# A change to a kernel

A Trainium2 kernel in Tile. Each change is traced through the code before it is run; then its result is given, and at the end why.

## The inputs

From the reference program:

~~~python
D_MODEL = 1024
BATCH = 1
SEQ = 256
DEPTH = 2
N_MEM = 256
NSA_HEADS = 8
NSA_KV_GROUPS = 2
NSA_HEAD_DIM = 64
NSA_CMP_LEN = 32
NSA_CMP_STRIDE = 16
NSA_CMP_HIDDEN = 256
NSA_SEL_LEN = 64
NSA_SEL_TOPK = 16
NSA_WINDOW = 512
NSA_Q_BLOCK = 64
NSA_Q_W = NSA_HEADS * NSA_HEAD_DIM
NSA_KV_W = NSA_KV_GROUPS * NSA_HEAD_DIM
RWKV_HEADS = 4
RWKV_HEAD_DIM = 64
RWKV_W = RWKV_HEADS * RWKV_HEAD_DIM
RWKV_DECAY_RANK = 64
RWKV_ICLR_RANK = 64
RWKV_GATE_RANK = 128
RWKV_LN_EPS = 64e-5
RWKV_SPLIT_SIZES = (RWKV_W, RWKV_W, RWKV_W, RWKV_DECAY_RANK, RWKV_ICLR_RANK, RWKV_GATE_RANK)
RWKV_SHIFT_W = 3 * RWKV_W + RWKV_DECAY_RANK + RWKV_ICLR_RANK + RWKV_GATE_RANK
S5_GROUPS = 16
S5_GROUP_WIDTH = 16
S5_STATE = 64
S5_W = S5_GROUPS * S5_GROUP_WIDTH
XA_HEADS = 4
XA_HEAD_DIM = 64
XA_W = XA_HEADS * XA_HEAD_DIM
D_FF = -(-8 * D_MODEL // (3 * 256)) * 256
IN_SPLIT_SIZES = (NSA_Q_W, 6 * NSA_KV_W, 3 * NSA_HEADS, RWKV_SHIFT_W, S5_W, 3 * D_MODEL)
ROPE_THETA = 10000.0
~~~

The reference program's inputs, by name, type and shape:

~~~text
x: float32 [1, 256, 1024]
mem: float32 [1, 256, 1024]
norm_gains: float32 [2, 6, 1024]
mem_norm: float32 [2, 1024]
w_in: float32 [2, 1024, 5656]
nsa_cmp_pos_k: float32 [2, 32, 64]
nsa_cmp_pos_v: float32 [2, 32, 64]
nsa_ck_w1: float32 [2, 2048, 256]
nsa_ck_w2: float32 [2, 256, 64]
nsa_cv_w1: float32 [2, 2048, 256]
nsa_cv_w2: float32 [2, 256, 64]
rwkv_mu: float32 [2, 1024]
rwkv_w0: float32 [2, 256]
rwkv_w2: float32 [2, 64, 256]
rwkv_a0: float32 [2, 256]
rwkv_a2: float32 [2, 64, 256]
rwkv_g2: float32 [2, 128, 256]
rwkv_k_k: float32 [2, 256]
rwkv_k_a: float32 [2, 256]
rwkv_r_k: float32 [2, 4, 64]
rwkv_ln_w: float32 [2, 256]
rwkv_ln_b: float32 [2, 256]
s5_lam_re: float32 [2, 16, 64]
s5_lam_im: float32 [2, 16, 64]
s5_log_dt: float32 [2, 16]
s5_b_re: float32 [2, 16, 64, 16]
s5_b_im: float32 [2, 16, 64, 16]
s5_c_re: float32 [2, 16, 16, 64]
s5_c_im: float32 [2, 16, 16, 64]
s5_d: float32 [2, 16, 16]
s5_w_glu: float32 [2, 256, 256]
w_up_nsa: float32 [2, 512, 1024]
w_up_rwkv: float32 [2, 256, 1024]
w_up_s5: float32 [2, 256, 1024]
w_out: float32 [2, 1024, 1024]
xa_w_q: float32 [2, 1024, 256]
xa_w_k: float32 [2, 1024, 256]
xa_w_v: float32 [2, 1024, 256]
xa_w_o: float32 [2, 256, 1024]
ffn_w_gate: float32 [2, 1024, 2816]
ffn_w_up: float32 [2, 1024, 2816]
ffn_w_down: float32 [2, 2816, 1024]
~~~

## The kernel

This version passes the check below. Parts that the changes do not touch are left out, as marked.

~~~python
import math
from contextlib import ExitStack
import numpy as np
import concourse.bass as bass
import concourse.tile as tile
from concourse import mybir
F = mybir.dt.float32
R = mybir.dt.float32r
I32 = mybir.dt.int32
AF = mybir.ActivationFunctionType
OP = mybir.AluOpType
AX = mybir.AxisListType
PSUM = bass.MemoryType.PSUM
L = 2
D = 1024
S = 256
P = 128
KT = D // P
DFF = 2816
NF = DFF // P
CDEC = math.exp(-0.5)
SCALE = 64 ** -0.5
NEG = -1e30
EPS = 1e-6
LN_EPS = 64e-5
CONST_COLS = {}
# ... lines 27 to 29 left out
    def add(name, a):
        a = np.asarray(a, np.float32).reshape(P, -1)
        CONST_COLS[name] = (sum(x.shape[1] for x in parts), a.shape[1])
        parts.append(a)
# ... lines 34 to 66 left out
def _cols(v):
    out = []
    for l in range(L):
        parts = []
        def add(name, a):
            COLS[name] = (sum(x.shape[1] for x in parts), a.shape[1])
            parts.append(a)
# ... lines 74 to 76 left out
        add("gm", col(v["mem_norm"][l]))
        add("mu", col(v["rwkv_mu"][l]))
        for n in ("w0", "a0", "k_k", "k_a", "ln_w", "ln_b"):
            add(n, col(v["rwkv_" + n][l]))
        add("r_k", col(v["rwkv_r_k"][l].reshape(-1)))
        add("lr", col(v["s5_lam_re"][l].reshape(-1)))
        add("li", col(v["s5_lam_im"][l].reshape(-1)))
        add("ldt", col(np.repeat(v["s5_log_dt"][l], 64)))
        add("s5d", col(v["s5_d"][l].reshape(-1)))
        add("posk", v["nsa_cmp_pos_k"][l].reshape(16, P).T)
        add("posv", v["nsa_cmp_pos_v"][l].reshape(16, P).T)
        out.append(np.concatenate(parts, 1))
    return np.ascontiguousarray(np.stack(out))
MATS = {}
def _mats(v):
    out = []
    for l in range(L):
        parts = []
        def add(name, a):
            a = a.reshape(P, -1)
            MATS[name] = (sum(x.shape[1] for x in parts), a.shape[1])
            parts.append(a)
        add("wa2", np.concatenate([v["rwkv_w2"][l], v["rwkv_a2"][l]], 0))
        add("g2", v["rwkv_g2"][l])
        add("ckw2", v["nsa_ck_w2"][l].reshape(2, P, 64).transpose(1, 0, 2))
        add("cvw2", v["nsa_cv_w2"][l].reshape(2, P, 64).transpose(1, 0, 2))
        for n in ("re", "im"):
            b = v["s5_b_" + n][l]
            B = np.zeros((4, 2, 16, 2, 2, 64), np.float32)
            C = np.zeros((2, 64, 8, 2, 16), np.float32)
            c = v["s5_c_" + n][l]
            for g in range(16):
                j, e = g // 2, g % 2
                B[j % 4, e, :, j // 4, e, :] = b[g].T
                C[e, :, j, e, :] = c[g].T
            add("B" + n, B.reshape(P, -1))
            add("C" + n, C.reshape(P, -1))
        add("glu", v["s5_w_glu"][l].reshape(2, P, 256).transpose(1, 0, 2))
        out.append(np.concatenate(parts, 1))
    return np.ascontiguousarray(np.stack(out))
def _ctiles(w):
    l, k, n = w.shape
    return w.reshape(l, k // P, P, n // P, P).transpose(0, 3, 2, 1, 4).reshape(l, n // P, P, k)
def _rows(w):
    l, k, n = w.shape
    return w.reshape(l, k // P, P, n).transpose(0, 2, 1, 3)
U = 1024
Z_ORDER = (6, 7, 2, 3, 0, 1, 4, 5, 8, 9)
KV2 = ((0, 3), (3, 6), (6, 8))
UNITS = {}
def _weights(v):
    parts = []
    def add(name, a):
        l, n, _, k = a.shape
        UNITS[name] = (sum(x.shape[1] for x in parts), n, k)
        if k < U:
            a = np.concatenate([a, np.zeros((l, n, P, U - k), a.dtype)], -1)
        parts.append(a)
    def rows(w, per):
        r = _rows(w)
        l, _, k, n = r.shape
# ... lines 138 to 145 stand in the diff
    add("kv2", r.reshape(L, P, 3, 840).transpose(0, 2, 1, 3))
    mg = _ctiles(w[:, :, o_mg:])
    add("mg", mg[:, 8:])
    un = v["w_up_nsa"].reshape(L, 2, 4, 64, D).transpose(0, 2, 1, 3, 4).reshape(L, 512, D)
    up = _ctiles(np.concatenate([un, v["w_up_rwkv"], v["w_up_s5"]], 1))
    add("up", np.stack([mg[:, :8], up], 2).reshape(L, 16, P, U))
# ... lines 152 to 160 stand in the diff
def layout(v):
    a = {"consts": CONSTS, "cols": _cols(v), "mats": _mats(v), "w": _weights(v)}
    a["x"] = v["x"].reshape(S, D)
    a["mem"] = v["mem"].reshape(S, D)
    a["gains"] = v["norm_gains"]
    a["w1"] = np.stack([_rows(v["nsa_ck_w1"]), _rows(v["nsa_cv_w1"])], 1)
    return {k: np.ascontiguousarray(x) for k, x in a.items()}
def body(tc, t, dbg):
    nc = tc.nc
    V, A, G, PE = nc.vector, nc.scalar, nc.gpsimd, nc.tensor
    V, A, G, PE = (WRAP(e) if WRAP else e for e in (V, A, G, PE))
    def phz(s):
        PHASE[0] = s
    ctx = ExitStack()
    const = ctx.enter_context(tc.tile_pool(name="const", bufs=1))
    wp = ctx.enter_context(tc.tile_pool(name="wp", bufs=2))
    ap = ctx.enter_context(tc.tile_pool(name="ap", bufs=1))
    pp = ctx.enter_context(tc.tile_pool(name="pp", bufs=1, space=PSUM))
    RAWS, AHEAD = 2, 3
    uid = [0]
    BUFS = {"tiny": 20, "b1": 8, "b2": 19, "b4": 6, "b8": 4}
    def nm(s):
        uid[0] += 1
        return f"{s}_{uid[0]}"
    def sb(shape, dt=F, tag=None, bufs=None):
        n = 1
        for s_ in shape[1:]:
            n *= s_
        if tag is None:
            for k_, w_ in (("tiny", 64), ("b1", 256), ("b2", 512), ("b4", 1024), ("b8", 2048)):
                if n <= w_:
                    tag = k_
                    break
            bufs = BUFS[tag]
        return ap.tile(list(shape), dt, tag=tag, name=nm(tag), bufs=bufs or 1)
    def ps(shape=(P, 512), tag="px", bufs=6, dt=F):
        return pp.tile(list(shape), dt, tag=tag, name=nm(tag), bufs=bufs)
    def dump(name, a):
        if name in dbg:
            nc.sync.dma_start(dbg[name], a)
    cst = const.tile([P, CONSTS.shape[1]], F, name="cst")
    nc.sync.dma_start(cst, t["consts"])
    C = {k_: cst[:, o:o + n] for k_, (o, n) in CONST_COLS.items()}
    ident = C["I"]
    def tr(out, in_):
        k = in_.shape[0]
        n = 1
        p0 = 0
        PE.transpose(out, in_, ident[:k, :k])
    def split(dst_h, dst_l, src):
        A.activation(dst_h, src, AF.Copy)
        V.tensor_sub(dst_l, src, dst_h.bitcast(F))
    def load_raw(src, n):
        raw = wp.tile([P, n], F, tag="raw", name=nm("raw"), bufs=RAWS)
        nc.sync.dma_start(raw, src)
        return raw
    class Weights:
        def __init__(self, order):
            self.todo = order
            self.ready = []
            self.raw = None
            self.n = 0
        def ahead(self, d):
            while self.n < len(self.todo) and len(self.ready) < d:
                l, u, k = self.todo[self.n]
                if self.raw is None:
                    two = self.n + 1 < len(self.todo) and self.todo[self.n + 1] == (l, u + 1, k)
                    raw = wp.tile([P, 2, U], F, tag="raw", name=nm("raw"), bufs=RAWS)
                    m = 2 if two else 1
                    nc.sync.dma_start(raw[:, :m, :k], t["w"][l, u:u + m, :, :k].rearrange("c p k -> p c k"))
                    src, self.raw = raw[:, 0, :k], raw[:, 1, :k] if two else None
                else:
                    src, self.raw = self.raw, None
                h = wp.tile([P, U], R, tag="wh", name=nm("wh"), bufs=AHEAD + 1)
                lo = wp.tile([P, U], R, tag="wl", name=nm("wl"), bufs=AHEAD + 1)
                split(h[:, :k], lo[:, :k], src)
                self.ready.append((h, lo))
# ... lines 238 to 243 left out
        def cols(self):
            return tuple(a.rearrange("p (a b) -> p a b", b=P) for a in self.get())
        def rows(self, per, n):
            h, lo = self.get()
            return [(h[:, q * n:(q + 1) * n], lo[:, q * n:(q + 1) * n]) for q in range(per)]
    def mm3(out, lh, ll, rh, rl, start, stop):
        PE.matmul(out, lh, rh, start=start, stop=False)
        PE.matmul(out, lh, rl, start=False, stop=False)
        PE.matmul(out, ll, rh, start=False, stop=stop)
    def wstat(out, w, xT, nk=KT, k0=0, start=True, stop=True):
        for k in range(nk):
            mm3(out, w[0][:, k0 + k, :], w[1][:, k0 + k, :], xT[0][:, k, :], xT[1][:, k, :],
                start and k == 0, stop and k == nk - 1)
    def rsqrt(h, n):
        i = sb([P, n], I32)
        V.tensor_scalar(i, h.bitcast(I32), 1, None, op0=OP.logical_shift_right)
        V.tensor_scalar(i, i, -1.0, -554214945.0, op0=OP.mult, op1=OP.add)
        y = i.bitcast(F)
        for it in range(3):
            q = sb([P, n])
            if n == 1:
                V.scalar_tensor_tensor(q, y, h, y, op0=OP.mult, op1=OP.mult)
            else:
                V.tensor_tensor(q, y, y, op=OP.mult)
                V.tensor_tensor(q, q, h, op=OP.mult)
            y2 = sb([P, n])
            V.scalar_tensor_tensor(y2, q, -1.5, y, op0=OP.add, op1=OP.mult)
            y = y2
        return y
    def rstd_of(sq, n=1, inv=1.0 / D, eps=EPS):
        h = sb([P, n])
        V.tensor_scalar(h, sq, 0.5 * inv, 0.5 * eps, op0=OP.mult, op1=OP.add)
        return rsqrt(h, n)
    def scaled(x):
        y = sb([P, D])
        a = sb([P, 1])
# ... lines 280 to 298 stand in the diff
            self.junk = sb([P, 512])
        def half(self, i, y):
            sl = slice(i * 512, (i + 1) * 512)
            A.activation(self.junk, y, AF.Square, accum_out=self.a[:, i:i + 1])
            V.tensor_mul(self.yg[:, sl], y, self.g[:, sl])
        def end(self):
            s1 = sb([P, 1])
            V.tensor_add(s1, self.a[:, 0:1], self.a[:, 1:2])
            r = rstd_of(s1)
            for i in range(2):
                sl = slice(i * 512, (i + 1) * 512)
                V.scalar_tensor_tensor(self.x[:, sl], self.yg[:, sl], r, self.x[:, sl], op0=OP.mult, op1=OP.add)
    def gain_row(l, n):
        g = sb([P, D])
        src = t["gains"][l, n]
        nc.scalar.dma_start(g, bass.AP(tensor=src.tensor, offset=src.offset, ap=[[0, P], [1, D]]))
        return g
    def gstt(out, a, sc, b, op0, op1):
        u = sb([P] + list(out.shape[1:]))
        G.tensor_scalar(u, a, sc, None, op0=op0)
        G.tensor_tensor(out, u, b, op=op1)
    def exp_small(x, n):
# ... lines 321 to 323 left out
        G.tensor_scalar(kf, xc, 1.4426950408889634, 12582912.0, op0=OP.mult, op1=OP.add)
# ... lines 325 to 335 left out
        ka, kb = k(), k()
        G.tensor_scalar(ka, kf, 0.5, 12582912.0, op0=OP.mult, op1=OP.add)
        G.tensor_scalar(ka, ka, -12582912.0, None, op0=OP.add)
        G.tensor_sub(kb, kf, ka)
        for z in (ka, kb):
# ... lines 341 to 344 left out
            G.tensor_mul(q2, q, i.bitcast(F))
            q = q2
        return q
    def params(l):
        cols = sb([P, t["cols"].shape[2]], F, "cols", 2)
        nc.scalar.dma_start(cols, t["cols"][l])
        mats = sb([P, t["mats"].shape[2]], F, "mats", 1)
        nc.scalar.dma_start(mats, t["mats"][l])
        c = {k_: cols[:, o:o + n] for k_, (o, n) in COLS.items()}
        m = {k_: mats[:, o:o + n] for k_, (o, n) in MATS.items()}
        return c, m
    def rwkv(st, c, m):
        half = sb([P, 8])
        V.tensor_scalar(half[:, 0:2], c["w0"], 0.5, None, op0=OP.mult)
        V.tensor_scalar(half[:, 2:4], c["a0"], 0.5, None, op0=OP.mult)
        V.tensor_scalar(half[:, 4:6], c["k_a"], 0.5, None, op0=OP.mult)
# ... lines 361 to 367 left out
        A.activation(sg, gl, AF.Tanh, scale=0.5)
        V.tensor_scalar(sg, sg, 1.0, 0.5, op0=OP.add, op1=OP.mult)
        yield
        pw, pa, pg = ps([P, 2, S]), ps([P, 2, S]), ps([P, 2, S])
# ... lines 372 to 385 left out
        V.tensor_scalar(sw, sw, 1.0, None, op0=OP.add)
# ... lines 387 to 395 left out
        A.activation(di, cs4, AF.Exp, scale=0.5 * CDEC)
# ... lines 397 to 413 left out
        rn = rsqrt(nv, 8)
        yield
        pt = ps([4, S])
# ... lines 417 to 424 left out
        kk = sb([P, 2, S])
# ... lines 426 to 432 left out
        ch = lambda a: a.rearrange("p j (c t) -> p j c t", t=64)
        V.scalar_tensor_tensor(ta, ta, 1.0, kk, op0=OP.add, op1=OP.mult)
# ... lines 435 to 461 left out
        def extra():
# ... lines 463 to 465 left out
            for src in (bt, kt_, v.rearrange("p j (c t) -> p j c t", t=64)):
                pt = ps([P, 2, 2, P])
# ... lines 468 to 494 left out
        for lv in range(6):
# ... lines 496 to 500 left out
            X = sb([P, 8, 64])
# ... lines 502 to 511 left out
            pq = ps([P, 2, 8, 32])
# ... lines 513 to 523 left out
        for _ in ex:
# ... lines 525 to 529 left out
        for cc in range(4):
# ... lines 531 to 536 left out
            rs = sb([P, 2, 64])
# ... lines 538 to 545 left out
            if cc < 3:
                pS = ps([P, 2, 64])
# ... lines 548 to 560 left out
            py = ps([P, 2, 64])
# ... lines 562 to 574 left out
        V.tensor_reduce(mn, ys, axis=AX.X, op=OP.add)
# ... lines 576 to 581 left out
        V.tensor_reduce(vr, y2, axis=AX.X, op=OP.add)
# ... lines 583 to 586 left out
        pt = ps([P, 2, S])
# ... lines 588 to 597 left out
        h, lo = sb([P, 2, S], R), sb([P, 2, S], R)
        split(h, lo, yo)
        st["yr"] = h, lo
    def s5_params(st, c, m):
# ... lines 602 to 608 left out
        th = tn()
        G.tensor_mul(th, c["li"], dt_)
        k = tn()
        G.tensor_scalar(k, th, 0.15915494309189535, 12582912.0, op0=OP.mult, op1=OP.add)
# ... lines 613 to 656 left out
        G.tensor_tensor(tmp, Ci, bcast(ci), op=OP.mult)
# ... lines 658 to 660 left out
        G.tensor_tensor(tmp, Cr, bcast(ci), op=OP.mult)
        G.tensor_tensor(tmp2, Ci, bcast(cr), op=OP.mult)
        gstt(CC[:, 2], tmp, -1.0, tmp2, op0=OP.mult, op1=OP.subtract)
        yield
        E0, W = sb([P, 2, 8, 32], F), sb([P, 2, 8, 8], F)
# ... lines 666 to 688 left out
        eng.tensor_tensor(u, x1, s_, op=OP.mult)
        eng.tensor_tensor(o0, o0, u, op=OP.subtract)
        eng.tensor_tensor(o1, x1, c_, op=OP.mult)
        eng.tensor_tensor(w, x0, s_, op=OP.mult)
        eng.tensor_tensor(o1, o1, w, op=OP.add)
    def s5(st, c, m):
# ... lines 695 to 697 left out
        def table(j):
            Ej = sb([P, 2, S])
            E0, W = E
# ... lines 701 to 708 left out
        u = st["u5"]
# ... lines 710 to 712 left out
        for j in range(8):
            q = slice(32 * (j % 4), 32 * (j % 4) + 32)
# ... lines 715 to 719 left out
            if j < 7:
                tables.append(table(j + 1))
# ... lines 722 to 729 left out
            mb = mag[:, j:j + 1].to_broadcast([P, S])
# ... lines 731 to 749 left out
        pg = ps([P, 2, S])
        glu = m["glu"].rearrange("p (k n) -> p k n", n=256)
        for J in range(2):
            for k in range(2):
                PE.matmul(pg[:, J], glu[:, k, J * P:(J + 1) * P], yg[:, k], start=k == 0, stop=k == 1)
        th = sb([P, 2, S])
        A.activation(th, pg, AF.Tanh, scale=0.25)
        V.scalar_tensor_tensor(th, th, 1.0, yg, op0=OP.add, op1=OP.mult)
        h, lo = sb([P, 2, S], R), sb([P, 2, S], R)
        A.activation(h, th, AF.Copy, scale=0.25)
        V.scalar_tensor_tensor(lo, th, 0.25, h.bitcast(F), op0=OP.mult, op1=OP.subtract)
        st["y5"] = h, lo
    def gelu2(x, shape):
        t1, t2 = sb(shape), sb(shape)
        A.activation(t1, x, AF.Square)
        V.tensor_scalar(t1, t1, 0.044715, 1.0, op0=OP.mult, op1=OP.add)
        V.tensor_mul(t1, t1, x)
        A.activation(t2, t1, AF.Tanh, scale=math.sqrt(2 / math.pi))
# ... lines 768 to 783 stand in the diff
                for wh, wl in W.rows(per, elems):
# ... lines 785 to 826 stand in the diff
                    V.tensor_copy(gt[g * 64:g * 64 + 64, 2 * i + cp].rearrange("p r b -> p (r b)"),
                                  ng[cp * 64:cp * 64 + 64, g * 12:g * 12 + 12])
        st["kr"], st["VS"], st["gt"] = kr, VS, gt
    def nsa(l, st, c, m):
        while "q" not in st:
            yield
        qu, qr = st["q"]
        qT, qrT = sb([P, 4, S]), sb([P, 4, S])
        for src, dst in ((qu, qT), (qr, qrT)):
            for r2 in range(2):
                pt = ps([P, 2, S])
                for rr in range(2):
                    for i in range(2):
                        tr(pt[:, rr, i * P:(i + 1) * P], src[i][:, 2 * r2 + rr].rearrange("p g d -> p (g d)"))
                A.activation(dst[:, 2 * r2:2 * r2 + 2], pt, AF.Copy)
                yield
        while "kvc" not in st:
# ... lines 844 to 846 left out
        for kv in range(2):
            pt = ps([P, S])
            for i in range(2):
                tr(pt[:, i * P:(i + 1) * P], kvc[i][:, kv])
# ... lines 851 to 853 left out
            for g in range(2):
                q = slice(g * 64, g * 64 + 64)
                T = sb([P, S])
                A.activation(T[0:64], pt[q], AF.Copy)
                V.tensor_copy(T[64:128, 0:255], pt[q, 1:256])
                src = bass.AP(tensor=T.tensor, offset=T.offset, ap=[T.ap[0], [2, 16], [16, 15]])
                V.tensor_tensor(FF[:, :, g, 0:15], src, pos[:, :, None].to_broadcast([P, 16, 15]), op=OP.add)
# ... lines 861 to 868 left out
        A.activation(H4.rearrange("p a b c -> p (a b c)"), ph_.rearrange("p a b -> p (a b)"), AF.Copy)
        yield
        phT = ps([P, 2, 2, 32])
        for kv in range(2):
            for ht in range(2):
                PE.matmul(phT[:, kv, ht], H4[:, kv, ht], C["I4"], start=True, stop=True)
# ... lines 875 to 896 left out
        kr, VS, gt = st["kr"], st["VS"], st["gt"]
        kT = sb([P, 2, S])
        pt = ps([P, 2, S])
# ... lines 900 to 904 left out
        pS = ps([P, 4, 4, 16])
        for ch in range(4):
# ... lines 907 to 913 left out
        mx = sb([P, 16])
        V.tensor_reduce(mx, Pc, axis=AX.X, op=OP.max)
        V.tensor_tensor(Pc, Pc, mx[:, :, None].to_broadcast([P, 16, 16]), op=OP.subtract)
        A.activation(Pc, Pc, AF.Exp)
        sm = sb([P, 16])
        V.tensor_reduce(sm, Pc, axis=AX.X, op=OP.add)
# ... lines 920 to 927 left out
        def scores(ch, br):
            nk = 64 * (ch + 1)
            PP = sb([P, 4, S])
            mx, sm = sb([P, 4]), sb([P, 4])
            for r2 in range(2):
                pS = ps([P, 2, S])
# ... lines 934 to 938 left out
                V.tensor_tensor(pS[:, :, nk - 64:nk], pS[:, :, nk - 64:nk],
                                C["cau"][:, None, :].to_broadcast([P, 2, 64]), op=OP.add)
                V.tensor_reduce(mx[:, 2 * r2:2 * r2 + 2], pS[:, :, 0:nk], axis=AX.X, op=OP.max)
                V.tensor_scalar(mx[:, 2 * r2:2 * r2 + 2], mx[:, 2 * r2:2 * r2 + 2], -SCALE, None, op0=OP.mult)
                for rr in range(2):
                    r = 2 * r2 + rr
                    A.activation(PP[:, r, 0:nk], pS[:, rr, 0:nk], AF.Exp, scale=SCALE, bias=mx[:, r:r + 1],
                                 accum_out=sm[:, r:r + 1])
            V.reciprocal(sm, sm)
            V.tensor_mul(sm, sm, gt[:, ch, :, 1 + br])
            for r in range(4):
                V.tensor_scalar(PP[:, r, 0:nk], PP[:, r, 0:nk], sm[:, r:r + 1], None, op0=OP.mult)
            return PP
        steps = [(ch, br) for ch in range(4) for br in range(2)]
# ... lines 953 to 955 left out
        py = None
        for n, (ch, br) in enumerate(steps):
# ... lines 958 to 960 left out
            nk = 64 * (ch + 1)
            nb = (nk + P - 1) // P
            if br == 0:
                pc_ = ps([16, 4, P])
                for r in range(4):
                    tr(pc_[:, r], Pc[:, ch * 4 + r])
                PcT = sb([16, 4, P])
                A.activation(PcT, pc_, AF.Copy)
            pTs = []
            for kb in range(nb):
                w = min(P, nk - kb * P)
                pt = ps([P, 4, P])
                for r in range(4):
                    tr(pt[0:w, r], PP[:, r, kb * P:kb * P + w])
                pT = sb([P, 4, P])
                if kb == 0:
                    A.activation(pT[0:w], pt[0:w], AF.Copy)
                else:
                    V.tensor_copy(pT[0:w], pt[0:w])
                pTs.append((w, pT))
            yield
            if br == 0:
                py = ps([P, 4, 64], tag="mm", bufs=2)
                for g in range(2):
                    q = slice(g * 64, g * 64 + 64)
                    PE.matmul(py[q], vc[0:15, q], PcT[0:15, :, q], start=True, stop=False)
            for kb, (w, pT) in enumerate(pTs):
                for g in range(2):
                    q = slice(g * 64, g * 64 + 64)
                    PE.matmul(py[q], VS[0:w, kb, br, q], pT[0:w, :, q], start=False, stop=br == 1 and kb == nb - 1)
            if br == 1:
                sl = slice(ch * 64, ch * 64 + 64)
                A.activation(y_h[:, :, sl], py, AF.Copy)
                V.tensor_sub(y_l[:, :, sl], py, y_h[:, :, sl].bitcast(F))
            yield
        st["yn"] = y_h, y_l
    order = []
    def units(l, *names):
        for n in names:
# ... lines 1000 to 1009 stand in the diff
    def drive(main, sides):
        sides = list(sides)
        live = True
        while live or sides:
            if live:
                live = next(main, "end") != "end"
            for s_ in list(sides):
                PHASE[0] = s_.__name__
# ... lines 1018 to 1024 stand in the diff
        omu = sb([P, 8])
        V.tensor_scalar(omu, c["mu"], -1.0, 1.0, op0=OP.mult, op1=OP.add)
        for n, i in enumerate(Z_ORDER):
            phz("z")
# ... lines 1029 to 1042 stand in the diff
        def gate(i):
            w = W.cols()
            pm = ps([P, S], tag="mm", bufs=2)
            for hf in range(2):
                phz("mg")
                wstat(pm, (w[0][:, 4 * hf:4 * hf + 4], w[1][:, 4 * hf:4 * hf + 4]),
# ... lines 1049 to 1055 stand in the diff
        st["mt"] = mh, ml
        for i in range(8):
            yield from gate(i)
            w = W.cols()
            acc = []
            for b, k0, nk, y in ((1, 4, 2, "yr"), (2, 6, 2, "y5"), (0, 0, 4, "yn")):
                while y not in st:
                    yield
                phz("up")
                pm = ps([P, S], tag="mm", bufs=2)
                wstat(pm, w, st[y], nk, k0)
                o = sb([P, S])
                V.scalar_tensor_tensor(o, th[8 * b + i], 1.0, pm, op0=OP.add, op1=OP.mult)
                acc.append(o)
            V.tensor_add(acc[0], acc[0], acc[1])
            V.tensor_add(acc[0], acc[0], acc[2])
            A.activation(mh[:, i], acc[0], AF.Copy, scale=0.5)
# ... lines 1073 to 1084 stand in the diff
            pm = ps([P, S], tag="mm", bufs=2)
            wstat(pm, W.cols(), mT)
            A.activation(kx[:, j], pm, AF.Copy)
        vx = sb([P, 2, S], F, "kvx", 2)
        pv = [ps(tag="mm", bufs=2) for _ in range(2)]
        k = 0
        for u in range(2):
            for wh, wl in W.rows(4, 256):
                for i in range(2):
                    sl = slice(i * P, (i + 1) * P)
                    mm3(pv[i][:, :256], mT[0][:, k, sl], mT[1][:, k, sl], wh, wl, k == 0, k == KT - 1)
                k += 1
        for i in range(2):
            A.activation(vx[:, i], pv[i][:, :256], AF.Copy)
        return kx, vx
    xt = []
    for i in range(2):
        x_ = sb([P, D], F, "x", 2)
        nc.sync.dma_start(x_, t["x"][i * P:(i + 1) * P])
        xt.append(x_)
    c, m = params(0)
# ... lines 1106 to 1114 stand in the diff
            mT = mem_norm(c)
        phz(f"wout_{l}")
# ... lines 1117 to 1221 stand in the diff
            st = {"nz": 0}
# ... lines 1223 to 1228 stand in the diff
        po = [Post(xt[i], g) for i in range(2)]
        LAST = 4
        held = []
        for k in range(NF):
            w = W.rows(1, D)[0]
            if k % 2 == 0:
                ah, al = sb([P, 2, S], R), sb([P, 2, S], R)
                split(ah, al, fa[k // 2])
            held.append((k, w, ah, al))
# ... lines 1238 to 1243 stand in the diff
                        for i in grp:
                            sl = slice(i * P, (i + 1) * P)
                            mm3(yps[i][hf], h_[:, k_ % 2, sl], l_[:, k_ % 2, sl], wh[:, cs_], wl[:, cs_],
                                k_ == 0, k_ == NF - 1)
# ... lines 1248 to 1261 stand in the diff
DEBUG = {}
WRAP = None
PHASE = [""]
def kernel(**inputs):
    import concourse.bacc as bacc
    from concourse.bass_utils import run_bass_kernel_spmd
    nc = bacc.Bacc("TRN2", target_bir_lowering=False, num_devices=1)
    arrays = layout({k: np.asarray(v) for k, v in inputs.items()})
    t = {k: nc.dram_tensor("in_" + k, a.shape, mybir.dt.from_np(a.dtype), kind="ExternalInput").ap()
         for k, a in arrays.items()}
    t["out"] = nc.dram_tensor("out_0_dram", (S, D), F, kind="ExternalOutput").ap()
    dbg = {k: nc.dram_tensor("dbg_" + k, s, F, kind="ExternalOutput").ap() for k, s in DEBUG.items()}
    with tile.TileContext(nc) as tc:
        body(tc, t, dbg)
    r = run_bass_kernel_spmd(nc, [{"in_" + k: a for k, a in arrays.items()}], core_ids=[0])
    return r.results[0]["out_0_dram"].reshape(1, S, D)
~~~

## The check

Each version is built for the chip and then run in the instruction-level simulator with its race detector on. The run must end, and the outputs must be finite and agree with the reference within bounds. A version can fail by a data race, a semaphore race, a deadlock, NaN or inf, wrong values, a read of memory that it has not written, or a refusal by the build. The simulator fills memory that was never written with NaN and refuses most reads of bytes that still belong to an earlier tile. Tile gives a tile its slot at its first write; tiles of one tag take their slots in the order in which the code first writes them, while other ready work may be reordered; a deadlock over slots is found when the kernel is built.

## Change 1, to the kernel above

~~~diff
--- before.py
+++ after.py
@@ -138,8 +138,8 @@
         return r.reshape(l, P, k // per, per * n).transpose(0, 2, 1, 3)
     w = v["w_in"]
     o_kv, o_ng, o_rw, o_s5, o_mg = 512, 1280, 1304, 2328, 2584
+    add("q", rows(w[:, :, :512], 2))
     add("rs", _ctiles(w[:, :, o_rw:o_mg])[:, list(Z_ORDER)])
-    add("q", rows(w[:, :, :512], 2))
     add("kv1", rows(w[:, :, 512:1024], 2))
     r = _rows(w[:, :, 1024:1304])
     r = np.concatenate([r, np.zeros((L, P, 1, 280), r.dtype)], 2)
@@ -152,9 +152,11 @@
     add("wo", np.concatenate([rows(v["w_out"][:, :, :512], 2), rows(v["w_out"][:, :, 512:], 2)], 1))
     add("xk", _ctiles(v["xa_w_k"]))
     add("xv", rows(v["xa_w_v"], 4))
-    add("xq", _ctiles(v["xa_w_q"]))
+    add("xq", rows(v["xa_w_q"], 4))
     add("xo", rows(v["xa_w_o"], 1))
-    add("gu", np.stack([_ctiles(v["ffn_w_gate"]), _ctiles(v["ffn_w_up"])], 2).reshape(L, 2 * NF, P, U))
+    fg, fu = v["ffn_w_gate"], v["ffn_w_up"]
+    add("guf", rows(np.concatenate([fg[:, :, :256], fu[:, :, :256]], 2), 2))
+    add("gu", np.stack([_ctiles(fg[:, :, 256:]), _ctiles(fu[:, :, 256:])], 2).reshape(L, 2 * NF - 4, P, U))
     add("wd", v["ffn_w_down"].reshape(L, NF, P, D))
     a = np.concatenate(parts, 1)
     return a
@@ -280,19 +282,35 @@
         A.activation(y, x, AF.Square, accum_out=a)
         V.tensor_scalar(y, x, rstd_of(a), None, op0=OP.mult)
         return y
-    def normT(xs, g):
-        h = sb([P, KT, S], R)
-        lo = sb([P, KT, S], R)
-        for k in range(0, KT, 2):
-            pt = ps([P, 2, S])
-            for kk in range(2):
-                for i in range(2):
-                    tr(pt[:, kk, i * P:(i + 1) * P], xs[i][:, (k + kk) * P:(k + kk + 1) * P])
-            for kk in range(2):
-                A.activation(h[:, k + kk, :], pt[:, kk, :], AF.Copy, scale=g[:, k + kk:k + kk + 1])
-                V.scalar_tensor_tensor(lo[:, k + kk, :], pt[:, kk, :], g[:, k + kk:k + kk + 1],
-                                       h[:, k + kk, :].bitcast(F), op0=OP.mult, op1=OP.subtract)
-        return h, lo
+    class NormT:
+        def __init__(self, g):
+            self.g = g
+            self.h, self.l = sb([P, KT, S], R), sb([P, KT, S], R)
+            self.hl = self.h, self.l
+            self.r = [None, None]
+        def tile(self, i, x):
+            sl = slice(i * P, (i + 1) * P)
+            g = self.g
+            for k in range(0, KT, 4):
+                pt = ps([P, 4, P])
+                for kk in range(4):
+                    tr(pt[:, kk], x[:, (k + kk) * P:(k + kk + 1) * P])
+                for kk in range(4):
+                    n = k + kk
+                    A.activation(self.h[:, n, sl], pt[:, kk], AF.Copy, scale=g[:, n:n + 1])
+                    V.scalar_tensor_tensor(self.l[:, n, sl], pt[:, kk], g[:, n:n + 1],
+                                           self.h[:, n, sl].bitcast(F), op0=OP.mult, op1=OP.subtract)
+        def stat(self, i, x):
+            a = sb([P, 1])
+            A.activation(sb([P, D]), x, AF.Square, accum_out=a)
+            self.r[i] = sb([P, 1], F, "rstd", 6)
+            V.tensor_copy(self.r[i], rstd_of(a))
+        def row(self):
+            pt = ps([P, S])
+            for i in range(2):
+                PE.matmul(pt[:, i * P:(i + 1) * P], self.r[i].to_broadcast([P, P]), ident, start=True, stop=True)
+            self.R = sb([P, S], F, "row", 1)
+            A.activation(self.R, pt, AF.Copy)
     class Post:
         def __init__(self, x, g):
             self.x, self.g, self.yg, self.a = x, g, sb([P, D]), sb([P, 2])
@@ -768,16 +786,37 @@
         o = sb(shape)
         V.scalar_tensor_tensor(o, t2, 1.0, x, op0=OP.add, op1=OP.mult)
         return o
-    def rope(src, n, cc, ss, view):
-        a, b = sb([P, n, 64]), sb([P, n, 64])
-        V.tensor_tensor(a, src, cc[:, None, :].to_broadcast([P, n, 64]), op=OP.mult)
-        V.tensor_tensor(b[:, :, 0:32], src[:, :, 32:64], ss[:, None, 0:32].to_broadcast([P, n, 32]), op=OP.mult)
-        V.tensor_tensor(b[:, :, 32:64], src[:, :, 0:32], ss[:, None, 32:64].to_broadcast([P, n, 32]), op=OP.mult)
-        V.tensor_tensor(view, a, b, op=OP.add)
-    def qkv(st, hT):
-        cc = C["cc"].rearrange("p (i d) -> p i d", i=2)
-        ss = C["ss"].rearrange("p (i d) -> p i d", i=2)
-        def rows(n, cnt, per, elems):
+    def rope(src, shape, cc, ss, view):
+        a, b = sb([P] + shape + [64]), sb([P] + shape + [64])
+        w = lambda t_, n: t_[(slice(None),) + (None,) * len(shape)].to_broadcast([P] + shape + [n])
+        G.tensor_tensor(a, src, w(cc, 64), op=OP.mult)
+        G.tensor_tensor(b[..., 0:32], src[..., 32:64], w(ss[:, 0:32], 32), op=OP.mult)
+        G.tensor_tensor(b[..., 32:64], src[..., 0:32], w(ss[:, 32:64], 32), op=OP.mult)
+        G.tensor_tensor(view, a, b, op=OP.add)
+    def rope_tables():
+        return (C[n].rearrange("p (i d) -> p i d", i=2) for n in ("cc", "ss"))
+    def q_part(st, nT):
+        cc, ss = rope_tables()
+        w = [x_ for u in range(4) for x_ in W.rows(2, 512)]
+        qu, qr = [], []
+        for i in range(2):
+            phz("qkv")
+            pq = ps(tag="mm", bufs=2)
+            sl = slice(i * P, (i + 1) * P)
+            for k in range(KT):
+                mm3(pq, nT.h[:, k, sl], nT.l[:, k, sl], *w[k], k == 0, k == KT - 1)
+            a, b = sb([P, 4, 2, 64]), sb([P, 4, 2, 64])
+            src = pq.rearrange("p (g r d) -> p g r d", g=2, d=64)
+            for g in range(2):
+                A.activation(a[:, :, g, :], src[:, g], AF.Copy, scale=nT.r[i])
+            rope(a, [4, 2], cc[:, i], ss[:, i], b)
+            qu.append(a)
+            qr.append(b)
+            yield
+        st["q"] = qu, qr
+    def kv_part(st, nT):
+        cc, ss = rope_tables()
+        def rows(cnt, per, elems):
             pq = [ps(tag="mm", bufs=2), ps(tag="mm", bufs=2)]
             k = 0
             for u in range(cnt):
@@ -785,42 +824,35 @@
                     if k < KT:
                         for i in range(2):
                             sl = slice(i * P, (i + 1) * P)
-                            mm3(pq[i][:, :elems], hT[0][:, k, sl], hT[1][:, k, sl], wh, wl, k == 0, k == KT - 1)
+                            mm3(pq[i][:, :elems], nT.h[:, k, sl], nT.l[:, k, sl], wh, wl, k == 0, k == KT - 1)
                     k += 1
                 yield pq
-        for pq in rows("q", 4, 2, 512):
-            yield
-        qu, qr = [], []
-        for i in range(2):
-            a, b = sb([P, 4, 2, 64]), sb([P, 4, 2, 64])
-            src = pq[i].rearrange("p (g r d) -> p g r d", g=2, d=64)
-            for g in range(2):
-                A.activation(a[:, :, g, :], src[:, g], AF.Copy)
-                rope(src[:, g], 4, cc[:, i], ss[:, i], b[:, :, g, :])
-            qu.append(a)
-            qr.append(b)
-        st["q"] = qu, qr
-        for pk in rows("kv1", 4, 2, 512):
+        for pk in rows(4, 2, 512):
             yield
         kvc, kr = [], []
         VS = sb([P, 2, 2, P])
         for i in range(2):
             a = sb([P, 2, P])
-            A.activation(a, pk[i][:, 0:256], AF.Copy)
+            A.activation(a, pk[i][:, 0:256], AF.Copy, scale=nT.r[i])
             kvc.append(a)
             b = sb([P, 2, 2, 64])
-            rope(pk[i][:, 256:384].rearrange("p (g d) -> p g d", d=64), 2, cc[:, i], ss[:, i], b[:, 0])
+            k_ = sb([P, 2, 64])
+            A.activation(k_, pk[i][:, 256:384], AF.Copy, scale=nT.r[i])
+            rope(k_, [2], cc[:, i], ss[:, i], b[:, 0])
             kr.append(b)
-            A.activation(VS[:, i, 0, :], pk[i][:, 384:512], AF.Copy)
+            A.activation(VS[:, i, 0, :], pk[i][:, 384:512], AF.Copy, scale=nT.r[i])
         st["kvc"] = kvc
-        for pk in rows("kv2", 3, 3, 280):
+        for pk in rows(3, 3, 280):
             yield
         gt = sb([P, 4, 4, 3])
         for i in range(2):
-            rope(pk[i][:, 0:128].rearrange("p (g d) -> p g d", d=64), 2, cc[:, i], ss[:, i], kr[i][:, 1])
-            A.activation(VS[:, i, 1, :], pk[i][:, 128:256], AF.Copy)
+            k_ = sb([P, 2, 64])
+            A.activation(k_, pk[i][:, 0:128], AF.Copy, scale=nT.r[i])
+            rope(k_, [2], cc[:, i], ss[:, i], kr[i][:, 1])
+            A.activation(VS[:, i, 1, :], pk[i][:, 128:256], AF.Copy, scale=nT.r[i])
             ng = sb([P, 24])
-            A.activation(ng, pk[i][:, 256:280], AF.Tanh, scale=0.5)
+            V.tensor_scalar(ng, pk[i][:, 256:280], nT.r[i], 0.5, op0=OP.mult, op1=OP.mult)
+            A.activation(ng, ng, AF.Tanh)
             V.tensor_scalar(ng, ng, 1.0, 0.5, op0=OP.add, op1=OP.mult)
             for g in range(2):
                 for cp in range(2):
@@ -1000,10 +1032,10 @@
             o, cnt, k = UNITS[n]
             order.extend((l, o + i, k) for i in range(cnt))
     for l in range(L):
-        units(l, "rs", "q", "kv1", "kv2", "mg", "up", "wo")
+        units(l, "q", "rs", "kv1", "kv2", "mg", "up", "wo")
         if l == 0:
             units(l, "xk", "xv")
-        units(l, "xq", "xo", "gu", "wd")
+        units(l, "xq", "xo", "guf", "gu", "wd")
         if l + 1 < L:
             units(l + 1, "xk", "xv")
     W = Weights(order)
@@ -1018,7 +1050,11 @@
                 if next(s_, "end") == "end":
                     sides.remove(s_)
             PHASE[0] = "main"
-    def mixer_main(l, st, hT, c):
+    def mixer_main(l, st, nT, c):
+        hT = nT.hl
+        yield from q_part(st, nT)
+        nT.row()
+        Rb = nT.R
         z = sb([P, 8, S])
         u5 = sb([P, 2, S])
         st["z"], st["u5"] = z, u5
@@ -1029,14 +1065,16 @@
             pm = ps([P, S], tag="mm", bufs=2)
             wstat(pm, W.cols(), hT)
             if i < 8:
-                A.activation(z[:, i], pm, AF.Copy, scale=omu[:, i:i + 1])
-                V.scalar_tensor_tensor(z[:, i, 1:], pm[:, 0:S - 1], c["mu"][:, i:i + 1], z[:, i, 1:],
+                zr = sb([P, S])
+                V.tensor_mul(zr, pm, Rb)
+                A.activation(z[:, i], zr, AF.Copy, scale=omu[:, i:i + 1])
+                V.scalar_tensor_tensor(z[:, i, 1:], zr[:, 0:S - 1], c["mu"][:, i:i + 1], z[:, i, 1:],
                                        op0=OP.mult, op1=OP.add)
             else:
-                A.activation(u5[:, i - 8], pm, AF.Copy)
+                V.tensor_mul(u5[:, i - 8], pm, Rb)
             st["nz"] = n + 1
             yield
-        for _ in qkv(st, hT):
+        for _ in kv_part(st, nT):
             yield
             phz("qkv")
         th = {}
@@ -1049,7 +1087,12 @@
                       (hT[0][:, 4 * hf:4 * hf + 4], hT[1][:, 4 * hf:4 * hf + 4]), 4, 0, hf == 0, hf == 1)
                 yield
             th[i] = sb([P, S], F, "th", 17)
-            A.activation(th[i], pm, AF.Tanh, scale=0.5)
+            if i < 8:
+                V.tensor_mul(th[i], pm, Rb)
+            else:
+                A.activation(th[i], pm, AF.Copy)
+                G.tensor_tensor(th[i], th[i], Rb, op=OP.mult)
+            A.activation(th[i], th[i], AF.Tanh, scale=0.5)
         for i in range(16):
             yield from gate(8 + i)
         mh, ml = sb([P, KT, S], R), sb([P, KT, S], R)
@@ -1073,12 +1116,12 @@
             V.scalar_tensor_tensor(ml[:, i], acc[0], 0.5, mh[:, i].bitcast(F), op0=OP.mult, op1=OP.subtract)
             yield
     def mem_norm(c):
-        memt = []
+        nT = NormT(c["gm"])
         for i in range(2):
             x_ = sb([P, D])
             nc.sync.dma_start(x_, t["mem"][i * P:(i + 1) * P])
-            memt.append(scaled(x_))
-        return normT(memt, c["gm"])
+            nT.tile(i, scaled(x_))
+        return nT.hl
     def mem_kv(mT):
         kx = sb([P, 2, S], F, "kvx", 2)
         for j in range(2):
@@ -1106,9 +1149,12 @@
     st = {"nz": 0}
     kvx = None
     phz("norm0_0")
-    hT = normT([scaled(x_) for x_ in xt], c["g0"])
+    nT = NormT(c["g0"])
+    for i in range(2):
+        nT.tile(i, xt[i])
+        nT.stat(i, xt[i])
     for l in range(L):
-        drive(mixer_main(l, st, hT, c), (rwkv(st, c, m), s5(st, c, m), nsa(l, st, c, m)))
+        drive(mixer_main(l, st, nT, c), (rwkv(st, c, m), s5(st, c, m), nsa(l, st, c, m)))
         mh, ml = st["mt"]
         phz(f"mem_{l}")
         if l == 0:
@@ -1117,105 +1163,127 @@
         g = gain_row(l, 1)
         yps = [[ps() for _ in range(2)] for _ in range(2)]
         po = [Post(xt[i], g) for i in range(2)]
-        for hf in range(2):
-            us = [w for u in range(4) for w in W.rows(2, 512)] if hf else None
-            for i in range(2) if hf else (None,):
-                for k in range(KT):
-                    if not hf:
-                        if k % 2 == 0:
-                            us = W.rows(2, 512)
-                        wh, wl = us[k % 2]
-                    else:
-                        wh, wl = us[k]
-                    for ii in range(2) if i is None else (i,):
-                        sl = slice(ii * P, (ii + 1) * P)
-                        mm3(yps[ii][hf], mh[:, k, sl], ml[:, k, sl], wh, wl, k == 0, k == KT - 1)
-                for ii in range(2) if i is None else (i,):
-                    po[ii].half(hf, yps[ii][hf])
-                if hf:
-                    po[i].end()
-        xs = [scaled(x_) for x_ in xt]
+        nT = NormT(c["g2"])
+        for k in range(KT):
+            if k % 2 == 0:
+                us = W.rows(2, 512)
+            wh, wl = us[k % 2]
+            for i in range(2):
+                sl = slice(i * P, (i + 1) * P)
+                mm3(yps[i][0], mh[:, k, sl], ml[:, k, sl], wh, wl, k == 0, k == KT - 1)
         for i in range(2):
-            dump(f"x1_{l}_{i}", xt[i])
+            po[i].half(0, yps[i][0])
+        us = [w for u in range(4) for w in W.rows(2, 512)]
+        for i in range(2):
+            phz(f"wout_{l}")
+            sl = slice(i * P, (i + 1) * P)
+            for k in range(KT):
+                mm3(yps[i][1], mh[:, k, sl], ml[:, k, sl], *us[k], k == 0, k == KT - 1)
+            po[i].half(1, yps[i][1])
+            po[i].end()
+            phz(f"norm2_{l}")
+            nT.tile(i, xt[i])
+            nT.stat(i, xt[i])
         if l == 0:
             phz(f"mem_{l}")
             kvx = mem_kv(mT)
         kx, vx = kvx
-        phz(f"norm2_{l}")
-        hT = normT(xs, c["g2"])
-        phz(f"xa_{l}")
-        qx = sb([P, 2, S])
-        for j in range(2):
-            pm = ps([P, S], tag="mm", bufs=2)
-            wstat(pm, W.cols(), hT)
-            A.activation(qx[:, j], pm, AF.Copy)
-        oh, ol = sb([P, 2, S], R), sb([P, 2, S], R)
-        PXs = []
-        for j in range(2):
+        g = gain_row(l, 3)
+        wq = [x_ for u in range(2) for x_ in W.rows(4, 256)]
+        wo = [W.rows(1, D)[0] for _ in range(2)]
+        n4 = NormT(c["g4"])
+        for i in range(2):
+            phz(f"xa_{l}")
+            sl = slice(i * P, (i + 1) * P)
+            r = nT.r[i]
+            pq = ps([P, 256], tag="mm", bufs=2)
+            for k in range(KT):
+                mm3(pq, nT.h[:, k, sl], nT.l[:, k, sl], *wq[k], k == 0, k == KT - 1)
+            qx = sb([P, 2, P])
+            A.activation(qx, pq, AF.Copy)
+            pt = ps([P, 2, P])
+            for j in range(2):
+                tr(pt[:, j], qx[:, j])
+            qT = sb([P, 2, P])
+            A.activation(qT, pt, AF.Copy)
+            rn = sb([P, 2])
+            V.tensor_scalar(rn[:, 0:1], r, SCALE, None, op0=OP.mult)
+            V.tensor_scalar(rn[:, 1:2], r, -SCALE, None, op0=OP.mult)
             PX = sb([P, 4, S])
-            sm = sb([P, 4])
-            for c2 in range(2):
+            sm, mx = sb([P, 4]), sb([P, 4])
+            for j in range(2):
                 pS = ps([P, 2, S])
-                for cc_ in range(2):
-                    ch = 2 * c2 + cc_
-                    for hp in range(2):
-                        q = slice(hp * 64, hp * 64 + 64)
-                        PE.matmul(pS[q, cc_], qx[q, j, ch * 64:ch * 64 + 64], kx[q, j], start=True, stop=True)
-                mx = sb([P, 2])
-                V.tensor_reduce(mx, pS, axis=AX.X, op=OP.max)
-                V.tensor_scalar(mx, mx, -SCALE, None, op0=OP.mult)
-                for cc_ in range(2):
-                    ch = 2 * c2 + cc_
-                    A.activation(PX[:, ch], pS[:, cc_], AF.Exp, scale=SCALE, bias=mx[:, cc_:cc_ + 1],
-                                 accum_out=sm[:, ch:ch + 1])
+                for hp in range(2):
+                    q = slice(hp * 64, hp * 64 + 64)
+                    PE.matmul(pS[:, hp], qT[q, j], kx[q, j], start=True, stop=True)
+                mj = mx[:, 2 * j:2 * j + 2]
+                V.tensor_reduce(mj, pS, axis=AX.X, op=OP.max)
+                V.tensor_scalar(mj, mj, rn[:, 1:2], None, op0=OP.mult)
+                for hp in range(2):
+                    h = 2 * j + hp
+                    A.activation(PX[:, h], pS[:, hp], AF.Exp, scale=rn[:, 0:1], bias=mx[:, h:h + 1],
+                                 accum_out=sm[:, h:h + 1])
             V.reciprocal(sm, sm)
-            for ch in range(4):
-                V.tensor_scalar(PX[:, ch], PX[:, ch], sm[:, ch:ch + 1], None, op0=OP.mult)
-            PXs.append(PX)
-        for j in range(2):
-            py = ps([P, 4, 64])
+            for h in range(4):
+                V.tensor_scalar(PX[:, h], PX[:, h], sm[:, h:h + 1], None, op0=OP.mult)
+            py = ps([P, 2, P])
             for kb in range(2):
                 pt = ps([P, 4, P])
-                for ch in range(4):
-                    tr(pt[:, ch], PXs[j][:, ch, kb * P:(kb + 1) * P])
+                for h in range(4):
+                    tr(pt[:, h], PX[:, h, kb * P:(kb + 1) * P])
                 pT = sb([P, 4, P])
                 if kb == 0:
                     A.activation(pT, pt, AF.Copy)
                 else:
                     V.tensor_copy(pT, pt)
-                for hp in range(2):
-                    q = slice(hp * 64, hp * 64 + 64)
-                    hd = (2 * j + hp) * 64
-                    PE.matmul(py[q], vx[:, kb, hd:hd + 64], pT[:, :, q], start=kb == 0, stop=kb == 1)
-            split(oh[:, j], ol[:, j], py.rearrange("p a b -> p (a b)"))
-        g = gain_row(l, 3)
-        yps = [[ps() for _ in range(2)] for _ in range(2)]
-        po = [Post(xt[i], g) for i in range(2)]
-        wo = [W.rows(1, D)[0] for _ in range(2)]
-        for i in range(2):
-            sl = slice(i * P, (i + 1) * P)
+                for j in range(2):
+                    for hp in range(2):
+                        h = 2 * j + hp
+                        PE.matmul(py[hp * 64:hp * 64 + 64, j], vx[:, kb, h * 64:h * 64 + 64], pT[:, h],
+                                  start=kb == 0, stop=kb == 1)
+            oh, ol = sb([P, 2, P], R), sb([P, 2, P], R)
+            split(oh, ol, py)
+            po = Post(xt[i], g)
             for hf in range(2):
                 cs_ = slice(hf * 512, (hf + 1) * 512)
+                yp = ps()
                 for k, (wh, wl) in enumerate(wo):
-                    mm3(yps[i][hf], oh[:, k, sl], ol[:, k, sl], wh[:, cs_], wl[:, cs_], k == 0, k == 1)
-                po[i].half(hf, yps[i][hf])
-            po[i].end()
-        xs = [scaled(x_) for x_ in xt]
+                    mm3(yp, oh[:, k], ol[:, k], wh[:, cs_], wl[:, cs_], k == 0, k == 1)
+                po.half(hf, yp)
+            po.end()
+            phz(f"norm4_{l}")
+            n4.tile(i, xt[i])
+            n4.stat(i, xt[i])
+        nT = n4
+        hT = nT.hl
+        fa = [sb([P, 2, S])]
+        wf = [x_ for u in range(4) for x_ in W.rows(2, 512)]
         for i in range(2):
-            dump(f"x2_{l}_{i}", xt[i])
-        phz(f"norm4_{l}")
-        hT = normT(xs, c["g4"])
-        phz(f"ffn_{l}")
-        fa = []
-        for i in range(NF):
+            phz(f"ffn_{l}")
+            sl = slice(i * P, (i + 1) * P)
+            pg = ps(tag="mm", bufs=2)
+            for k in range(KT):
+                mm3(pg, nT.h[:, k, sl], nT.l[:, k, sl], *wf[k], k == 0, k == KT - 1)
+            s_ = sb([P, 256])
+            A.activation(s_, pg[:, 0:256], AF.Silu, scale=nT.r[i])
+            V.scalar_tensor_tensor(s_, pg[:, 256:512], nT.r[i], s_, op0=OP.mult, op1=OP.mult)
+            pt = ps([P, 2, P])
+            for j in range(2):
+                tr(pt[:, j], s_[:, j * P:(j + 1) * P])
+            A.activation(fa[0][:, :, sl], pt, AF.Copy)
+        nT.row()
+        Rb2 = nT.R[:, None, :].to_broadcast([P, 2, S])
+        for i in range(2, NF):
             pgu = ps([P, 2, S], tag="mm", bufs=2)
             for b in range(2):
                 wstat(pgu[:, b], W.cols(), hT)
             if i % 2 == 0:
                 fa.append(sb([P, 2, S]))
             s_ = fa[-1][:, i % 2]
-            A.activation(s_, pgu[:, 0], AF.Silu)
-            V.tensor_mul(s_, s_, pgu[:, 1])
+            tg = sb([P, 2, S])
+            V.tensor_tensor(tg, pgu, Rb2, op=OP.mult)
+            A.activation(s_, tg[:, 0], AF.Silu)
+            G.tensor_tensor(s_, s_, tg[:, 1], op=OP.mult)
         phz(f"mem_{l}")
         if l + 1 < L:
             c, m = params(l + 1)
@@ -1223,6 +1291,7 @@
             for _ in s5_params(st, c, m):
                 pass
             mT = mem_norm(c)
+            nT = NormT(c["g0"])
         phz(f"down_{l}")
         g = gain_row(l, 5)
         yps = [[ps() for _ in range(2)] for _ in range(2)]
@@ -1238,6 +1307,7 @@
             if NF - LAST <= k < NF - 1:
                 continue
             for grp in ((0, 1),) if k < NF - 1 else ((0,), (1,)):
+                phz(f"down_{l}")
                 for hf in range(2):
                     cs_ = slice(hf * 512, (hf + 1) * 512)
                     for k_, (wh, wl), h_, l_ in held:
@@ -1248,14 +1318,16 @@
                     if k == NF - 1:
                         po[grp[0]].half(hf, yps[grp[0]][hf])
                 if k == NF - 1:
-                    po[grp[0]].end()
+                    i = grp[0]
+                    po[i].end()
+                    if l + 1 < L:
+                        phz(f"norm0_{l+1}")
+                        nT.tile(i, xt[i])
+                        nT.stat(i, xt[i])
             held = []
         if l + 1 < L:
             phz(f"mem_{l}")
-            xs = [scaled(x_) for x_ in xt]
             kvx = mem_kv(mT)
-            phz(f"norm0_{l+1}")
-            hT = normT(xs, c["g0"])
     for i in range(2):
         nc.sync.dma_start(t["out"][i * P:(i + 1) * P], xt[i])
     ctx.close()
~~~

### Trace

1. The diff, in order.
   - `_weights`: "q" goes before "rs"; "xq" becomes `rows(...,4)`; new "guf"; "gu" shrinks to 2*NF-4 units.
   - `NormT` replaces `normT`: two [P,8,256] tiles (tag b8, 4 slots), px banks for transposes, tags "rstd" (6) and "row" (1).
   - `rope` moves to `G`; `q_part` and `kv_part` replace `qkv`, scaling by `nT.r`.
   - `order` follows the new units.
   - `mixer_main` and the gates multiply by `Rb`.
   - `mem_norm` uses `NormT`.
   - wout: `nT.tile`/`nT.stat` are interleaved per row tile.
   - Cross attention is rewritten per row tile, with `py = ps([P, 2, P])`.
   - FFN: a first part from "guf", then `tg` scaled by `Rb2`.
   - Down: the next layer's norm is interleaved.

2. Do weight units match reads? "q" has 8/2 = 4 units, and `q_part` takes 4 with `W.rows(2, 512)` before any "rs". "xq" is [1024,256], four k-tiles per unit, so 2 units; the code takes `range(2)` with `W.rows(4, 256)`. "xo" supplies 2. "guf" is 1024×512: 4 units, read as 4×2 rows. "gu" covers 2560/128 = 20 column tiles twice, so 40 units, and the loop `range(2, NF)` takes 20×2. Order xk, xv, xq, xo, guf, gu, wd agrees with the calls. Counts close.

3. Can four held units starve? wh/wl have AHEAD + 1 = 4 slots. `wq` and `wo` together hold 4, `wf` holds 4, `q_part` holds 4. Nothing done while they are held needs a fifth: the reads of `wq` and `wo` in both row tiles precede the first `wf` read. The body of `get` is left out, but a look-ahead split that lacks a slot can be passed by other ready work.

4. b8 slots in layer 0 at wout. Live: `mh`, `ml`, `mT.h`, `mT.l`, all four. `nT.tile(0, ...)` writes `self.h` before the i=1 matmuls read `mh` and before `mem_kv` reads `mT`. Is that a cycle? The activation into h waits for a release. The i=1 matmuls need only `mh`, `ml`, `us` and bank yps[1][1]. First-write order in px is yps00, yps10, yps01, two transpose banks, yps11: six tiles for six slots, and the first two are also freed by `half(0)`. So those matmuls are ready work and can pass the blocked activation; finishing them frees `mh` and `ml`, which become nT.h and nT.l. No cycle. Later `n4` takes mT's two slots after `mem_kv`; at down, the new mT takes two and the g0 `NormT` two, after n4's last FFN read.

5. px at down: yps fill 4 banks, tile 0 uses 2 for transposes, tile 1 reuses freed ones. b4 in cross attention: `g`, `PX`, `yg` and one `stat` scratch, at most 4 of 6 in program order. b2 in FFN: 11 fa tiles plus short-lived `tg`; the slots are 19. No starvation visible.

6. Is the deferred scale right? `tile` transposes raw x, scales by gain. Row-major results are scaled by `nT.r[i]`; feature-major ones by `Rb`. `row()` multiplies r broadcast over columns as stationary by `ident`: output[m,n] = r[n], as required. The token shift uses `zr`, already scaled, so each neighbour keeps its own factor. `mem_norm` passes `scaled(x_)`, so no factor is owed. The attention logits use `rn[:, 0:1]` = r·SCALE and bias max·(−r·SCALE), valid since r is positive.

7. Engine legality. `rope` on `G` reads `a` or `k_`, both SBUF copies made by `A.activation`; PSUM never reaches `G`. In the gates, `G` multiplies `th[i]` after the copy out of `pm`. `V.tensor_mul(zr, pm, Rb)` and `tg` have one PSUM input each. `fa[0]` is fully written: two row halves, both j, before the down split.

8. Which accumulation groups share a bank? `pS[:, hp]` is a single matmul per region with start and stop: nothing accumulates. `pq` and `pg` hold one group each. `pgu[:, 0]` finishes all its k before `pgu[:, 1]` starts. `yp` is one group per bank.

9. `py = ps([P, 2, P])` is 256 fp32, 1 KiB in one 2 KiB bank. The loop is kb outside, then j, then hp, with
   `PE.matmul(py[hp * 64:hp * 64 + 64, j], ..., start=kb == 0, stop=kb == 1)`.
   By hand for hp=0 (partitions 0-63, quadrants 0 and 1):
   - kb=0, j=0: start. Bits cleared, columns 0-127 written, their bits set.
   - kb=0, j=1: start. By the Trainium skill's PSUM page, a start matmul clears the bits, not data, over the whole 2 KiB bank in the quadrants it writes. Columns 0-127 lose their bits; 128-255 are written and set.
   - kb=1, j=0: start is False, bits of 0-127 are clear, so the product overwrites the kb=0 sum.
   - kb=1, j=1: bits set, adds correctly.
   The same happens for hp=1 in quadrants 2 and 3.

10. Could anything restore the bits? Between kb=0 and kb=1 come transposes of PX into `pt`, another px tile and so another bank, and copies to pT. Matmuls run in program order on one engine, and all target one accumulator; if the scheduler moved the independent j regions, it would need j=0's two halves to run before j=1's start, while kb=1 waits on later transposes and a copy. The written order, the natural one, loses the half. The removed code had a separate `py = ps([P, 4, 64])` per j, each closed before the next, so this sharing is new.

11. Effect: heads 0 and 1 keep only memory rows 128-255 of their softmax average; rows 0-127 are dropped, for both row tiles and both layers. The result is finite, goes through `split(oh, ol, py)`, xo and the normalised residual add, and so is not small in the output. Bank bytes are all written, so no NaN and no unwritten read.

12. Weighing: slots, unit counts and operands close on the printed lines. The interleaved groups in `py` give a wrong sum. The forecast is finite wrong values, first arising in layer 0's cross attention.

Verdict before the run: it gives wrong values (chance of passing: 4 in 100).

### Result

The version failed with a data race.

~~~text
PsumBankConflict: PSUM bank conflict (core 0): PE WRITE(px_885_4347) and the earlier PE WRITE(px_885_4347) both use PSUM bank 4, partitions 0-31, and nothing orders them: the earlier instruction is PE instruction #2168 and engine PE is only synchronized with PE instructions through #2163. PSUM collision: two Tensor Engine matmuls from different row tiles (stationary operands at SBUF partitions 0 and 64, tiling mode 64x128) write the same PSUM bank quadrant (partitions 0-127 and 0-127) without ordering. The PE array runs different row tiles of one tiling mode concurrently; on trn2 this is NRT error 1004 (PSUM_COLLISION) at 4 or more fp32 columns per matmul and silently wrong sums at 1-2 columns.
Prior Instruction I-4348 :  PE Matmult wait:S[Activation_49]>=308 out=[dt.float32@px_885_4347_set:[[512, 128], [1, 256]]] in=[dt.float32@kvx_848_4159_set:[[512, 64], [1, 256]], dt.float32@b1_880_4339_set:[[256, 64], [1, 128]]] start_tensor_calc=True stop_tensor_calc=True tile_size=(64, 128) tile_position=(0, 0) 
Current Instruction I-4349 :  PE Matmult out=[dt.float32@px_885_4347_set+256:[[512, 128], [1, 256]]] in=[dt.float32@kvx_848_4159_set+32768:[[512, 64], [1, 256]], dt.float32@b1_880_4339_set+16384:[[256, 64], [1, 128]]] start_tensor_calc=True stop_tensor_calc=True tile_size=(64, 128) tile_position=(64, 0)  update:S[PE_49]+=6
~~~

## Trying a fix

The message names two start-and-stop PE matmuls, I-4348 and I-4349, writing px_885_4347 at offsets 0 and 256: one PSUM bank, 4. Each output spans partitions 0-127, but the stationary operands start at SBUF partitions 0 and 64. These are `PE.matmul(pS[:, hp], qT[q, j], kx[q, j], ...)` for hp = 0 and 1. The change put both heads into `ps([P, 2, S])` with all 128 output partitions; the removed `pS[q, cc_]` kept the heads in different quadrants. Step 8 looked only at accumulation, yet distinct row tiles run concurrently. A repair can give each row tile its own bank; ordering through a reader would also serve, but separate tiles are simpler. Separately, step 9's fault in `py` stands: each accumulation group must close before the next start in its quadrants.

~~~diff
--- before.py
+++ after.py
@@ -1213,14 +1213,15 @@
             sm, mx = sb([P, 4]), sb([P, 4])
             for j in range(2):
-                pS = ps([P, 2, S])
+                pS = [ps([P, S]) for _ in range(2)]
                 for hp in range(2):
                     q = slice(hp * 64, hp * 64 + 64)
-                    PE.matmul(pS[:, hp], qT[q, j], kx[q, j], start=True, stop=True)
+                    PE.matmul(pS[hp], qT[q, j], kx[q, j], start=True, stop=True)
                 mj = mx[:, 2 * j:2 * j + 2]
-                V.tensor_reduce(mj, pS, axis=AX.X, op=OP.max)
+                for hp in range(2):
+                    V.tensor_reduce(mj[:, hp:hp + 1], pS[hp], axis=AX.X, op=OP.max)
                 V.tensor_scalar(mj, mj, rn[:, 1:2], None, op0=OP.mult)
                 for hp in range(2):
                     h = 2 * j + hp
-                    A.activation(PX[:, h], pS[:, hp], AF.Exp, scale=rn[:, 0:1], bias=mx[:, h:h + 1],
+                    A.activation(PX[:, h], pS[hp], AF.Exp, scale=rn[:, 0:1], bias=mx[:, h:h + 1],
                                  accum_out=sm[:, h:h + 1])
             V.reciprocal(sm, sm)
@@ -1228,4 +1229,5 @@
                 V.tensor_scalar(PX[:, h], PX[:, h], sm[:, h:h + 1], None, op0=OP.mult)
             py = ps([P, 2, P])
+            pTs = []
             for kb in range(2):
                 pt = ps([P, 4, P])
@@ -1237,8 +1239,10 @@
                 else:
                     V.tensor_copy(pT, pt)
-                for j in range(2):
-                    for hp in range(2):
-                        h = 2 * j + hp
-                        PE.matmul(py[hp * 64:hp * 64 + 64, j], vx[:, kb, h * 64:h * 64 + 64], pT[:, h],
+                pTs.append(pT)
+            for j in range(2):
+                for hp in range(2):
+                    h = 2 * j + hp
+                    for kb in range(2):
+                        PE.matmul(py[hp * 64:hp * 64 + 64, j], vx[:, kb, h * 64:h * 64 + 64], pTs[kb][:, h],
                                   start=kb == 0, stop=kb == 1)
             oh, ol = sb([P, 2, P], R), sb([P, 2, P], R)
~~~

Each score matmul now owns a bank, so row tiles 0 and 64 never meet in one. In `py` both kb halves of a group run before any later start in the same quadrants, so no partial sum is overwritten. The cost is four score tiles per row tile in the six px slots, all released after their Exp, and two live `pT` tiles among 19 b2 slots. The remaining risk is a later fault hidden by the early stop. Chance of passing: 84 in 100.

The patched version passed the check.

The pass bears out the cause for `pS`: the two heads' score matmuls now write separate banks. The regrouping in `py` passed with it but was not tested alone, and the patched version was not run on a chip. Both are cures without undoing the change. A bank for each row tile is one repair and not the only one: quadrants of its own for each row tile, as in the removed `pS[q, cc_]`, or an ordering between the two writes would also meet the rule. The matmuls into `py` are now all written after both `pT` copies. No other printed place shows the slip.

## Why change 1 failed

The rule, from the Trainium skill's PSUM page: Tensor Engine writes from different row tiles of one tiling mode into one bank quadrant need ordering. Tile gives them queue order only. In the removed code `pS[q, cc_]` took the same `q` as the contraction, so each row tile had quadrants of its own.

The `pS` fault is real on the chip: that page reports error 1004 for such writes at four or more columns, and these have 256.

For `py` the rule is that no `start=True` matmul of another group may run in a group's bank and quadrants while that group is still open.

The trace in hindsight. Step 8 went wrong: "`pS[:, hp]` is a single matmul per region with start and stop: nothing accumulates." That is true, but the step never asked whether two row tiles write one bank. The printed `qT[q, j]`, with partition starts 0 and 64, showed it. The matmuls into `py` contract over all 128 partitions, so that collision does not arise there.

Steps 9 and 10 hold by the PSUM page, but the race stopped the run before their outcome could show.

Step 12's forecast of finite wrong values named that later fault and the wrong kind of failure; the verdict that the version fails was right.

To carry over. When matmuls whose operands start at different partitions, such as 0 and 64 here, write the same output partitions, check that the row tiles write different PSUM banks or are ordered by more than the queue, besides checking the accumulation groups. Row tiles that write different quadrants of one bank do not collide.
